# A change to a kernel

A Trainium2 kernel in Tile for eight cores. Each change is traced through the code before it is run; then its result is given, and at the end why.

## The inputs

From the reference program:

~~~python
D_MODEL = 2048
BATCH = 1
SEQ = 256
DEPTH = 2
RMS_EPS = 1e-6
GLA_WIDTH = D_MODEL // 2
GLA_HEADS = 4
GLA_KEY_WIDTH = GLA_WIDTH // 2
GLA_DK = GLA_KEY_WIDTH // GLA_HEADS
GLA_DV = GLA_WIDTH // GLA_HEADS
GLA_GATE_RANK = 16
GLA_GATE_TAU = 16.0
GLA_CHUNK = 64
GLA_SPLITS = (GLA_KEY_WIDTH, GLA_KEY_WIDTH, GLA_WIDTH, GLA_WIDTH, GLA_GATE_RANK)
GLA_COLS = sum(GLA_SPLITS)
RWKV_WIDTH = D_MODEL - GLA_WIDTH
RWKV_HEAD = 64
RWKV_HEADS = RWKV_WIDTH // RWKV_HEAD
RWKV_DECAY_LORA = max(32, int(round(1.8 * RWKV_WIDTH ** 0.5 / 32)) * 32)
RWKV_AAA_LORA = max(32, int(round(1.8 * RWKV_WIDTH ** 0.5 / 32)) * 32)
RWKV_GATE_LORA = max(32, int(round(0.6 * RWKV_WIDTH ** 0.8 / 32)) * 32)
RWKV_SPLITS = (RWKV_WIDTH, RWKV_WIDTH, RWKV_WIDTH, RWKV_DECAY_LORA, RWKV_AAA_LORA, RWKV_GATE_LORA)
RWKV_COLS = sum(RWKV_SPLITS)
RWKV_LN_EPS = RWKV_HEAD * 1e-5
MIX_IN_COLS = GLA_COLS + RWKV_COLS
MOBA_HEADS = 16
MOBA_HD = D_MODEL // MOBA_HEADS
MOBA_BLOCK = 256
~~~

## The kernel

This version passes the check below. Parts that the changes do not touch are left out, as marked.

~~~python
import math
import numpy as np
from concourse import mybir
import concourse.bass as bass
AX = ("core_a", "core_b", "hbm")
BF = mybir.dt.bfloat16
F32 = mybir.dt.float32
U16 = mybir.dt.uint16
I32 = mybir.dt.int32
ACT = mybir.ActivationFunctionType
OP = mybir.AluOpType
XY = mybir.AxisListType
PE = mybir.EngineType.PE
ORD = {PE, mybir.EngineType.DVE, mybir.EngineType.Activation, mybir.EngineType.Pool, mybir.EngineType.SP}
G8 = [list(range(8))]
KAPPA = -0.6065306597126334
K2 = 0.5 * KAPPA
SYNC = mybir.DependencyInfo(mybir.DependencyClass.Sync, mybir.DependencyReason.DATA)
NOSYNC = mybir.DependencyInfo(mybir.DependencyClass.NoSync, mybir.DependencyReason.DATA)
def input_shard_spec():
    col = (None, None, AX)
    return {
        "mix_in_w": col, "mix_out_w": col, "attn_out_w": col,
        "ffn_gate_w": col, "ffn_up_w": col, "ffn_down_w": (None, AX, None),
        "norm_ffn": (None, AX), "norm_final": (AX,),
        "rwkv_w0": (None, AX), "rwkv_a0": (None, AX), "rwkv_k_k": (None, AX), "rwkv_k_a": (None, AX),
        "rwkv_ln_w": (None, AX), "rwkv_ln_b": (None, AX), "rwkv_r_k": (None, AX, None),
        "rwkv_w2": col, "rwkv_a2": col, "rwkv_g2": col,
        "gla_gate_w2": (None, None, ("core_a", "core_b")), "gla_gate_b": (None, ("core_a", "core_b")),
        "gla_norm": (None, "hbm"),
    }
EARLY = ("dl", "twa", "sqk", "th", "km", "rn", "kn", "am", "E2")
MERGE = ("n2", "d20", "d21", "d30", "d31", "dl00", "dl01", "dl10", "dl11", "X00", "X01", "X10", "X11")
def const_tables():
# ... lines 35 to 39 left out
    def blk(b):
        return (i[:, None] // b == i[None, :] // b).astype(np.float32)
# ... lines 42 to 50 left out
    D = (s - (t + 128)).astype(np.float32)
    M = np.where(D <= 0, 0.0, -1e30).astype(np.float32)
# ... lines 53 to 59 left out
class Lanes:
    LAT = 0.12
    def __init__(self):
        self.free, self.tok, self.lock, self.gens = {}, {}, {}, []
    def add(self, prio, gen, at=0.0):
        self.gens.append([prio, gen, at, None, None])
        self.step(self.gens[-1], None)
    def step(self, g, val):
        try:
            g[3] = g[1].send(val)
        except StopIteration:
            g[3] = "end"
    def settle(self):
        moved = True
        while moved:
            moved = False
            for g in sorted(self.gens, key=lambda g: (g[2], g[0])):
                r = g[3]
# ... lines 78 to 82 left out
                        continue
                    g[2] = max([g[2]] + [self.tok[t] for t in r[1:]])
                elif r[0] == "S":
                    if r[1][:2] in ("oA","h0","h1","P1","gu","dn","oT","r0","r1","kT"): print("TOK", r[1], round(24.2+g[2] + (r[2] if len(r) > 2 else 0.0),1))
                    self.tok[r[1]] = g[2] + (r[2] if len(r) > 2 else 0.0)
                elif r[0] == "L":
                    if any(self.lock.get(n) is None and n in self.lock for n in r[1:]):
                        continue
                    for n in r[1:]:
                        g[2] = max(g[2], self.lock.get(n, 0.0))
                        self.lock[n] = None
                elif r[0] == "U":
                    for n in r[1:]:
                        self.lock[n] = g[2]
                elif r[0] == "P":
                    g[0] = r[1]
                else:
                    continue
                moved = True
                self.step(g, None)
    def run(self):
        while True:
# ... lines 105 to 108 left out
            for g in self.gens:
                if g[3][0] != "E":
                    continue
                for e, d in g[3][1]:
                    c.append((max(g[2] - (self.LAT if e == g[4] == "T" else 0), self.free.get(e, 0.0)), g[0], e, d, g))
            assert c, ("stuck", [(g[0], g[3]) for g in self.gens])
            best = min(c, key=lambda x: x[:2])
            for x in c:
                if x[1] < best[1] and x[2] == best[2] and x[0] < best[0] + (1.0 if best[1] > 8.5 else 0.6) * best[3]:
                    best = x
            s, _, e, d, g = best
            self.free[e] = s + d
            g[2] = s + d + self.LAT
            g[4] = e
            self.step(g, e)
def E_(*opts):
    return ("E", [(opts[i], opts[i + 1]) for i in range(0, len(opts), 2)])
def kernel(tc, ins, outs):
    import ml_dtypes
# ... lines 128 to 134 left out
    V, S, T, GP = nc.vector, nc.scalar, nc.tensor, nc.gpsimd
    dma = nc.sync.dma_start
    NCB = cb_np.shape[1]
    with tc.sbuf_pool(name="wp", bufs=1) as wp, tc.sbuf_pool(name="sb", bufs=1) as sb, \
# ... lines 139 to 142 left out
        def ov(h, region, shape, dt, name):
            n = int(np.prod(shape[1:])) * (4 if dt == F32 else 2)
            o = bump.get((h, region), 6688 if region == "m" else 0)
            bump[(h, region)] = o + (n + 31) // 32 * 32
            return (mx0, mx1)[h].tile(shape, dt, name=name, offset=o)
        later_tiles = {}
        def lt(h, shape, dt, name):
            if (h, name) not in later_tiles:
                later_tiles[(h, name)] = ov(h, "l", shape, dt, f"{name}_l{h}")
            return later_tiles[(h, name)]
        def pt(name, bank):
            return psp.tile([128, 512], F32, name=name, tag=f"{bank}_{half[0]}")
        def ptb(name, bank):
            return psp.tile([128, 8, 128], BF, name=name, tag=f"{bank}_{half[0]}")
        def mm(out, lhsT, rhs, start=True, stop=True):
            return T.matmul(out, lhsT, rhs, start=start, stop=stop)
        def rsqrt_mean(y, ss, n, eps, nm):
            t = sb.tile([128, 2], F32, name="nt_" + nm)
            V.tensor_scalar(t[:, 0:1], ss, 0.5 / n, 0.5 * eps, OP.mult, OP.add)
            V.tensor_scalar(y.bitcast(I32), t[:, 0:1].bitcast(I32), -0.5, 1597463007.0 - 2.0 ** 22, OP.mult, OP.add)
            for _ in range(2):
                V.scalar_tensor_tensor(t[:, 1:2], y, t[:, 0:1], y, OP.mult, OP.mult)
                V.scalar_tensor_tensor(y, t[:, 1:2], 1.5, y, OP.subtract, OP.mult)
        g2 = nc.gpsimd.dma_start
        idt = sb.tile([128, 128], BF, name="idt")
        pr0 = sb.tile([16, 128], BF, name="pr0")
        x_sb = [sb.tile([128, 2048], BF, name=f"x_sb{h}", tag=f"t1{h}") for h in range(2)]
        wm = wp.tile([128, 16, 806], BF, name="wm", tag="w_a")
        def ld_wm(a, b):
            dma(out=wm[:, a:b, :], in_=ins["mix_in_w"][0, a * 128:b * 128, :].rearrange("(k p) c -> p k c", p=128))
        q2 = nc.scalar.dma_start
        pr = sb.tile([12, 128], BF, name="pr")
        q2(out=idt[:], in_=id_d[:, :])
        dma(out=x_sb[0][:, 0:1024], in_=ins["x"][0, 0:128, 0:1024])
        q2(out=pr0[:], in_=ins["norm_mix"][0, :].rearrange("(k p) -> k p", p=128))
        ld_wm(0, 2)
        dma(out=x_sb[0][:, 1024:2048], in_=ins["x"][0, 0:128, 1024:2048])
# ... lines 180 to 184 left out
        dma(out=x_sb[1][:], in_=ins["x"][0, 128:256, :])
        ident = idt[:]
        lw2 = sb.tile([128, 5, 128], BF, name="lw2")
# ... lines 188 to 194 left out
        cb = sb.tile([128, NCB], BF, name="cb")
        dma(out=cb[:], in_=cb_d[:, :])
        dma(out=lw2[:, 2, :], in_=ins["rwkv_g2"][0, 0:128, :])
        dma(out=lw2[96:128, 3, :], in_=ins["rwkv_g2"][0, 128:160, :])
        pr2 = sb.tile([6, 128], BF, name="pr2")
        dma(out=pr2[0:2, :], in_=ins["norm_mix"][1, bass.ds(pid * 256, 256)].rearrange("(k p) -> k p", p=128))
        dma(out=pr2[2:6, :], in_=ins["norm_ffn"][:, :].rearrange("l (k p) -> (l k) p", p=128))
        fb = sb.tile([128, 640], BF, name="fb")
        dma(out=fb[:, 0:128], in_=ins["rwkv_ln_w"][0:1, :].to_broadcast([128, 128]))
        dma(out=fb[:, 128:256], in_=ins["rwkv_ln_b"][0:1, :].to_broadcast([128, 128]))
        dma(out=fb[:, 256:384], in_=ins["gla_norm"][0:1, :].to_broadcast([128, 128]))
        flight = []
        def wdma(out, in_, gate=None):
            i = dma(out=out, in_=in_)
            if gate:
                tc.add_manual_dep(i.ins, pins[gate].ins.name, SYNC, reason="gate")
            n = 3 if len(flight) < 20 else 2
            if len(flight) >= 3:
                tc.add_manual_dep(i.ins, flight[-n].ins.name, SYNC, reason="throttle")
            elif flight_gate:
                tc.add_manual_dep(i.ins, flight_gate[0].ins.name, SYNC, reason="gate")
            flight.append(i)
        flight_gate = []
        wmo = wp.tile([128, 16, 256], BF, name="wmo", tag="w_o")
        wg, wu = [[[[None] * 4 for j in range(2)] for l in range(2)] for _ in range(2)]
        wd = [None, None]
        def load_mo():
            for c in range(4):
                wdma(wmo[:, 4 * c:4 * c + 4, :], ins["mix_out_w"][0, c * 512:(c + 1) * 512, :].rearrange("(k p) c -> p k c", p=128))
        def load_gu(l, a=0, b=8, gate=None):
            for j in range(2):
                nj, c0 = 384 - 64 * j, j * 384
                for c in range(4):
                    if not a <= 4 * j + c < b:
                        continue
                    for t, w_, nm in ((wg, "ffn_gate_w", "g"), (wu, "ffn_up_w", "u")):
                        t[l][j][c] = wp.tile([128, 4, nj], BF, name=f"w{nm}{l}{j}{c}", tag=f"w_{nm}{j}{c}")
                        wdma(t[l][j][c][:], ins[w_][l, c * 512:(c + 1) * 512, c0:c0 + nj].rearrange("(k p) c -> p k c", p=128), gate)
                        gate = None
        def load_dn(l):
            wd[l] = wp.tile([128, 6, 2048], BF, name=f"wd{l}", tag="w_a")
            for k in range(5):
                wdma(wd[l][:, k, :], ins["ffn_down_w"][l, k * 128:(k + 1) * 128, :], {(0, 0): "se00", (1, 0): "dn10"}.get((l, k)))
            wdma(wd[l][0:64, 5, :], ins["ffn_down_w"][l, 640:704, :])
        half[0] = 0
        S.preload_act_table_set("exp_and_others")
        p0 = ptb("p0", "b")
        T.transpose(p0[:, 0, 0:16], pr0[:, :], ident[0:16, 0:16])
        pb0 = sb.tile([128, 16], BF, name="pb0")
        V.tensor_copy(pb0[:], p0[:, 0, 0:16])
        hres = [sb.tile([128, 2, 128], F32, name=f"hres{h}") for h in range(2)]
        Pgb = wp.tile([128, 2, 8, 806], BF, name="Pgb", tag="w_p")
        Pg = [Pgb[:, h, :, :] for h in range(2)]
        xgb = sb.tile([128, 2, 16, 128], BF, name="xgb", tag="t2")
        pps, sss, pk_ = {}, {}, {}
        def x_tr(h, c):
            half[0] = h
            p = ptb(f"xt{h}{c}", f"c{c}")
            for k in range(8):
                T.transpose(p[:, k, :], x_sb[h][:, (8 * c + k) * 128:(8 * c + k + 1) * 128], ident)
            for a in (0, 4):
                k = 8 * c + a
                V.tensor_tensor(xgb[:, h, k:k + 4, :], p[:, a:a + 4, :], pb0[:, k:k + 4].unsqueeze(2).to_broadcast([128, 4, 128]), OP.mult)
        def x_ss(h):
            ss = sss[h] = sb.tile([128, 2], F32, name=f"ssx{h}")
            sq = (mx0, mx1)[h].tile([128, 2048], BF, name=f"sqx{h}", offset=2048)
            S.activation(sq[:], x_sb[h][:], ACT.Square, accum_out=ss[:, 0:1])
            rsqrt_mean(ss[:, 1:2], ss[:, 0:1], 2048, 1e-6, f"x{h}")
            half[0] = h
            pps[h] = [pt(f"pp{h}{j}", "bg"[j]) for j in range(2)]
        def proj_k(h, k):
            for j in range(2):
                i = mm(pps[h][j][:, 0:403], xgb[:, h, k, :], wm[:, k, j * 403:(j + 1) * 403], k == 0, k == 15)
                if j == 0:
                    pk_[h, k] = i
        def proj_send(h):
            ss, pp = sss[h], pps[h]
            po = (mx0, mx1)[h].tile([128, 806], BF, name=f"po{h}", offset=6144)
            S.activation(po[:, 0:403], pp[0][:, 0:403], ACT.Copy, scale=ss[:, 1:2])
            i = V.tensor_scalar(po[:, 403:806], pp[1][:, 0:403], ss[:, 1:2], None, OP.mult)
            if h == 0:
                flight_gate.append(i)
                load_mo()
                load_gu(0, 0, 2)
            with tc.collective(replica_groups=G8, shared_outs=[Pg[h]], sems=1, stream=f"s{h}") as cc:
                i = cc.remote_dma_broadcast_einops(Pg[h], po[:], remote_sem=cc.sems[0], repeat="R p f -> S p R f")
                cc.wait_inc(cc.sems[0], i, acquire=[Pg[h]])
        def own_x(h):
            half[0] = h
            p = ptb(f"xr{h}", "g")
            for c in range(2):
                T.transpose(p[:, c, :], x_sb[h][:, bass.ds(pid * 256 + c * 128, 128)], ident)
            S.copy(hres[h][:], p[:, 0:2, :])
            if h == 0:
                T.transpose(p[:, 2, 0:6], pr2[:, :], ident[0:6, 0:6])
                V.tensor_copy(pf[:, 0:5], p[:, 2, 0:5])
                V.tensor_copy(pf[:, 17:18], p[:, 2, 5:6])
# ... lines 292 to 301 left out
        pf = sb.tile([128, 28], F32, name="pf")
        def params():
            yield E_("T", 0.1)
            half[0] = 0
            psw = ptb("psw", "c0")
            i = T.transpose(psw[:, 0, 0:12], pr[:, :], ident[0:12, 0:12])
            tc.add_manual_dep(i.ins, pk_[0, 15].ins.name, NOSYNC, reason="order")
            yield E_("V", 0.6)
            V.tensor_copy(pf[:, 5:17], psw[:, 0, 0:12])
            V.tensor_scalar(pf[:, 18:20], pf[:, 11:13], 0.5, None, OP.mult)
            V.tensor_scalar(pf[:, 20:21], pf[:, 14:15], 0.5, None, OP.mult)
            V.tensor_scalar(pf[:, 21:22], pf[:, 14:15], -0.5, 1.0, OP.mult, OP.add)
            V.tensor_scalar(rkb[:], cb[:, C_HM:C_HM + 2], pf[:, 15:16], None, OP.mult)
# ... lines 315 to 317 left out
        V.memset(pf[:, 25:26], -0.5)
        V.memset(pf[:, 26:27], 0.5)
        V.memset(pf[:, 27:28], 64e-5)
        gc16 = sb.tile([128, 2], F32, name="gc16")
        V.memset(gc16[:, 0:1], -1.0 / 16)
        V.memset(gc16[:, 1:2], 1.0 / 16)
        rkb = sb.tile([128, 2], BF, name="rkb")
        ones_t = sb.tile([128, 128], F32, name="ones_t")
# ... lines 326 to 332 left out
        trw = [sb.tile([128, 6, 132], BF, name=f"trw{h}") for h in range(2)]
        V.memset(trw[0][:, :, 0:1], 0.0)
        attm_ = [sb.tile([128, 128], BF, name=f"attm{h}") for h in range(2)]
        sc4_ = [[sb.tile([128, 4, 128], BF, name=f"sc4{h}{j}") for j in range(2)] for h in range(2)]
        nd1_ = [sb.tile([128, 2, 128], BF, name=f"nd1{h}") for h in range(2)]
        CS_ = [sb.tile([128, 129], F32, name=f"CS{h}") for h in range(2)]
        for h in range(2):
# ... lines 340 to 343 left out
            V.memset(CS_[h][:, 0:1], 0.0)
        lns, tanhs, pins, later, steps = {}, {}, {}, [], {}
        class Half:
            pass
# ... lines 348 to 353 left out
            def w(shape, dt, nm):
                reg = "e" if nm in EARLY else "t" if nm in MERGE else "m"
                if nm not in made:
                    made[nm] = ov(h, reg, shape, dt, f"{nm}_{h}")
                return made[nm]
# ... lines 359 to 367 left out
        def bank(h):
            return {b: f"{b}{h}" for b in ("c0", "c1", "b", "g")}
        def shift(h, j):
            c = ctx[h]
            V.scalar_tensor_tensor(c.lr[:, j, :], c.dl[:, j, :], pf[:, 5 + j:6 + j], c.tr[:, j, 1:129], OP.mult, OP.add)
        def shift_pool(h, j):
            c = ctx[h]
            o = c.lr[:, j, :]
            GP.tensor_tensor(o, c.tr[:, j, 0:128], c.tr[:, j, 1:129], OP.subtract)
            GP.tensor_scalar(o, o, pf[:, 5 + j:6 + j], None, OP.mult)
            GP.tensor_tensor(o, o, c.tr[:, j, 1:129], OP.add)
        def seed(y, v):
            V.tensor_scalar(y.bitcast(I32), v.bitcast(I32), -0.5, 1597463007.0 - 2.0 ** 22, OP.mult, OP.add)
        def newton(y, v, t, d):
            for _ in range(2):
                yield E_("V", d)
                V.tensor_tensor(t, y, y, OP.mult)
                yield E_("V", d)
                V.tensor_tensor(t, t, v, OP.mult)
                yield E_("V", d)
                V.scalar_tensor_tensor(y, t, 1.5, y, OP.subtract, OP.mult)
        def proj_b():
            half[0] = 1
            yield E_("T", 0.9)
            x_tr(1, 0)
            yield E_("T", 0.9)
            x_tr(1, 1)
            yield ("W", "xgb")
            for k in range(16):
                yield E_("T", 0.42)
                proj_k(1, k)
            yield ("S", "proj1")
        def proj_b_out():
            yield ("W", "proj1")
            yield E_("S", 0.5)
            yield E_("V", 0.55)
            yield E_("G", 0.8)
            proj_send(1)
            yield ("S", "P1", 6.8)
        def xgb_clock():
            yield ("S", "xgb", 1.7)
# ... lines 409 to 564 left out
        def g_gate(h):
            c, k_ = ctx[h], bank(h)
            P = c.P
# ... lines 568 to 626 left out
        def evac(h, j, small):
            if h == 0:
                return E_("S", 0.16) if small and j == 0 else E_("S", 0.28) if j == 0 else E_("V", 0.2) if small else E_("V", 0.34)
            return E_("S", 0.16, "V", 0.2) if small else E_("S", 0.28, "V", 0.34)
        def cp(e, dst, src):
            return (S.copy if e == "S" else V.tensor_copy)(dst, src)
        def g_head(h, j):
            c, k_ = ctx[h], bank(h)
            def grow(name, d, parts, extra=None):
                half[0] = h
                p = pt(name, f"c{j}")
                v = p[:, 0:384].rearrange("p (a t) -> p a t", a=3)
                mm(v[:, 0:2, :], ident, d, True, False)
                for a_ in range(2):
                    mm(v[:, a_, :], parts[a_][0], parts[a_][1], False, a_ == 1)
                if extra:
                    mm(v[:, 2, :], extra[0], extra[1])
                return v
# ... lines 645 to 660 left out
            for l in range(4):
# ... lines 662 to 665 left out
                X = c.w([128, 128], BF, f"X{l % 2}{j}")
# ... lines 667 to 686 left out
        def g_side(h):
            c, k_ = ctx[h], bank(h)
            yield ("W", f"tr{h}")
            if h == 0:
                yield ("W", "P1")
            yield E_("G", 1.35)
            shift_pool(h, 2)
            yield ("S", f"lr2{h}")
            yield ("W", f"fk{h}")
            yield E_("G", 0.38)
            GP.tensor_tensor(c.rkk[:], c.lr[:, 0, :], c.fk[:], OP.mult)
            yield ("S", f"rkk{h}")
        def g_edone(h):
            yield ("W", f"psc{h}", f"th1{h}")
            yield ("S", f"edone{h}")
        def g_side2(h):
# ... lines 703 to 746 left out
            BB = c.BB = c.w([128, 128], F32, "BB")
            LG = c.LG = c.w([128, 128], F32, "LG")
# ... lines 749 to 782 left out
        def g_tail(h):
# ... lines 784 to 792 left out
            U = c.U = c.w([128, 128], BF, "U")
# ... lines 794 to 850 left out
        def g_state(h):
# ... lines 852 to 859 left out
            srw = sb.tile([128, 128], F32, name="srw")
# ... lines 861 to 865 left out
        def g_gla(h):
            c, k_ = ctx[h], bank(h)
            P = c.P
            og_ = P[:, bass.ds(pid * 128 + 2048, 128)]
            yield ("W", f"az{h}")
            yield from gla_body(h, c, k_, P)
        def g_gq(h):
            c = ctx[h]
            og_ = c.P[:, bass.ds(pid * 128 + 2048, 128)]
            yield ("W", f"gq{h}", "P1", *(("h00",) if h else ()))
            yield E_("G", 0.25)
            GP.tensor_scalar(c.gq[:], c.gq[:], 0.5, 0.5, OP.mult, OP.add)
            yield E_("G", 0.38)
            GP.tensor_tensor(c.gq[:], c.gq[:], og_, OP.mult)
            yield E_("G", 0.38)
            GP.tensor_tensor(c.gq[:], c.gq[:], fb[:, 256:384], OP.mult)
            yield ("S", f"gqd{h}")
        def gla_body(h, c, k_, P):
# ... lines 884 to 945 left out
            if h == 0:
# ... lines 947 to 960 left out
                sgl = sb.tile([128, 256], F32, name="sgl")
# ... lines 962 to 966 left out
        def g_post(h):
# ... lines 968 to 981 left out
            if h == 1:
                osb_l.append(sb.tile([128, 2, 2048], BF, name="o_sb", tag="t2"))
                yield ("S", "osb")
            yield from g_send(h, 2)
            yield ("W", "ldgu1")
            yield from g_ffn(h, 1)
            yield from g_fin(h)
        def g_loads():
            yield ("W", "h00")
# ... lines 991 to 996 left out
            make_bias()
            yield ("S", "bias")
            yield ("W", "gu00", "gu10")
            load_gu(1)
# ... lines 1001 to 1004 left out
        def g_ffn(h, l):
            p = BASE[h]
            n = 2 * l
            yield ("P", FP[h] + 2 * l)
            yield ("L", f"c0{h}", f"c1{h}")
            lanes.add(p - 0.1, g_rstd(h, True), lanes.tok[f"h{h}{n}"])
            yield from gu(h, l, 0, 0, 16)
            yield ("W", f"r{h}{n}")
            p = BASE[h]
            lanes.add(p - 0.1, g_silu(h, 0), lanes.free["T"])
            lanes.add(p - 0.1, g_atr0(h, l), lanes.free["T"])
            yield ("L", f"b{h}", f"g{h}")
            yield from gu(h, l, 1, 0, 16)
            yield ("S", f"gu{h}{l}")
            p = BASE[h]
            lanes.add(p - 0.1, g_silu(h, 1), lanes.free["T"])
            lanes.add(p - 0.1, g_atr1(h, l), lanes.free["T"])
            yield ("W", f"at0{h}{l}", f"lddn{l}")
            yield ("L", f"c1{h}")
            yield E_("T", 0.8)
            dn(h, l, 0, 0, 3)
            yield ("W", f"at1{h}{l}")
            for q in range(4):
                if q == 0:
                    yield E_("T", 0.9)
                    dn(h, l, 0, 3, 6)
                else:
                    yield ("L", ("c1", "b", "g", "c1")[q] + str(h))
                    yield E_("T", 0.8)
                    dn(h, l, q, 0, 3)
                    yield E_("T", 0.9)
                    dn(h, l, q, 3, 6)
                p = BASE[h]
                lanes.add(p - 0.1, g_dcopy(h, l, q), lanes.free["T"])
            yield ("S", f"dn{h}{l}")
            yield ("P", BASE[h])
            yield ("W", f"dc{h}{l}0", f"dc{h}{l}1", f"dc{h}{l}2", f"dc{h}{l}3")
            yield E_("G", 2.6)
            a2a(h, zr[h], zt[h])
            yield ("L", f"c0{h}")
            yield E_("T", 1.06)
            zsum(h, l)
            if l == 0:
                yield E_("V", 0.4)
                V.tensor_tensor(hres[h][:], phs[h][:, 0:256].rearrange("p (c t) -> p c t", c=2), hres[h][:], OP.add)
                yield ("U", f"c0{h}")
                yield from g_send(h, 1)
        def g_atr0(h, l):
            yield ("W", f"act0{h}{l}")
            yield ("L", f"c0{h}")
            yield E_("T", 0.2)
            atr(h, 0)
            yield E_("S", 0.36)
            atr_c(h, 0)
            yield ("S", f"at0{h}{l}")
        def g_atr1(h, l):
            yield ("W", f"act1{h}{l}")
            yield E_("T", 0.2)
            atr(h, 1)
            yield E_("S", 0.26)
            atr_c(h, 1)
            yield E_("V", 0.13)
            atr_c(h, 2)
            yield ("U", f"c0{h}")
            yield ("S", f"at1{h}{l}")
        def g_dcopy(h, l, q):
            e = yield E_("S", 0.48, "V", 0.6)
            dcopy(h, q, e)
            yield ("U", ("c1", "b", "g", "c1")[q] + str(h))
            yield ("S", f"dc{h}{l}{q}")
        def g_attn(h):
            p = BASE[h]
            yield ("W", "ldat", "bias")
            yield ("L", f"c0{h}", f"c1{h}")
            lanes.add(p - 0.1, g_rstd(h, False), lanes.tok[f"h{h}1"])
            for k in range(16):
                yield E_("T", 0.4)
# ... lines 1082 to 1085 left out
            pqk, pvv = ast[h]
            r = rs_[h]
            qk = lt(h, [128, 512], BF, "qk")
            yield E_("S", 0.36)
            S.activation(qk[:, 0:256], pqk[:, 0:256], ACT.Copy, scale=r[:, 1:2])
            yield E_("V", 0.36)
            V.tensor_scalar(qk[:, 256:512], pqk[:, 256:512], r[:, 1:2], None, OP.mult)
# ... lines 1093 to 1143 left out
        def g_logits(h, nk):
            yield E_("T", 0.14 * (h + 1))
            half[0] = h
            qT = lt(h, [128, 2, 128], BF, "qT")
            pl = pt(f"pl{h}", "g")
            plv = pl[:].rearrange("p (j s) -> p j s", j=2)
            for j in range(2):
                mm(plv[:, j, 0:nk], qT[:, j, :], kT[:, j, 0:nk])
            return plv
        def g_vcopy(h):
            yield E_("S", 0.36, "V", 0.36)
            S.activation(vT[h][:], ast[h][1][:, 0:256], ACT.Copy, scale=rs_[h][:, 1:2])
            yield ("U", f"c1{h}")
            yield ("S", f"v{h}")
        def g_res_tok(h):
            yield ("L", f"g{h}")
            idf_t = lt(h, [128, 128], F32, "idf")
            yield E_("V", 0.16)
            V.tensor_copy(idf_t[:], ident)
            hb = lt(h, [128, 2, 128], F32, "htok")
            yield E_("T", 0.45)
            half[0] = h
# ... lines 1166 to 1173 left out
        def g_fin(h):
            p = BASE[h]
            half[0] = h
            yield ("W", f"htok{h}")
            hf = lt(h, [128, 256], F32, "hf")
            sqf = lt(h, [128, 256], BF, "sqh")
            ssf = sb.tile([128, 1], F32, name=f"ssf{h}")
            yield E_("V", 0.36)
            V.tensor_tensor(hf[:], phs[h][:, 0:256], hts[h][:].rearrange("p c t -> p (c t)"), OP.add)
            yield ("U", f"c0{h}")
            yield E_("S", 0.4)
            S.activation(sqf[:], hf[:], ACT.Square, accum_out=ssf[:])
            yield E_("V", 0.3)
            V.tensor_tensor(pay[h][:, 0:256], hf[:], fb[:, 384:640], OP.mult)
            yield E_("V", 0.2)
            hi_lo(h, ssf[:])
            yield E_("G", 2.5)
            gather(h, hAll[h][:], pay[h][:])
            yield from g_rstd(h, False)
            yield ("W", "osb")
            r = rs_[h]
            o = osb_l[0]
            def v(a, b):
                return o[:, h, a * 256:b * 256].rearrange("p (r f) -> p r f", r=b - a)
            yield E_("S", 0.8)
            S.activation(v(0, 3), hAll[h][:, 0:3, 0:256], ACT.Copy, scale=r[:, 1:2])
            nc.scalar.dma_start(out=outs[0][0, h * 128:(h + 1) * 128, 0:768], in_=o[:, h, 0:768])
            yield E_("V", 0.8)
            V.tensor_scalar(v(3, 8), hAll[h][:, 3:8, 0:256], r[:, 1:2], None, OP.mult)
            dma(out=outs[0][0, h * 128:(h + 1) * 128, 768:2048], in_=o[:, h, 768:2048])
        BASE, FP = [9, 1], [9, 5]
        make_b = []
        bias = sb.tile([128, 2, 256], F32, name="bias")
        def make_bias():
            cf = lt(0, [128, 512], F32, "cf")
            slo = sb.tile([128, 2], F32, name="slo")
            g2(out=cf[:], in_=cf_d[:, 0:512])
            g2(out=slo[:], in_=sl_d[bass.ds(pid, 1), :].to_broadcast([128, 2]))
            g2(out=fb[:, 384:640], in_=ins["norm_final"][:].unsqueeze(0).to_broadcast([128, 256]))
            for j in range(2):
                i = V.scalar_tensor_tensor(bias[:, j, :], cf[:, 0:256], slo[:, j:j + 1], cf[:, 256:512], OP.mult, OP.add)
        def gather(h, dst, src):
            with tc.collective(replica_groups=G8, shared_outs=[dst], sems=1, stream=f"s{h}") as cc:
                i = cc.remote_dma_broadcast_einops(dst, src, remote_sem=cc.sems[0], repeat="R p f -> S p R f")
                cc.wait_inc(cc.sems[0], i, acquire=[dst])
        def a2a(h, dst, src):
            with tc.collective(replica_groups=G8, shared_outs=[dst], sems=1, stream=f"s{h}") as cc:
                i = cc.remote_dma_broadcast_einops(dst, src, remote_sem=cc.sems[0], rearrange="R p S f -> S p R f")
                cc.wait_inc(cc.sems[0], i, acquire=[dst])
        oTt = [sb.tile([128, 2, 128], BF, name=f"oT{h}") for h in range(2)]
        oAllb = sb.tile([128, 2, 8, 256], BF, name="oAllb", tag="t2")
        oAll = [oAllb[:, h, :, :] for h in range(2)]
        pay = [sb.tile([128, 258], BF, name=f"pay{h}") for h in range(2)]
        hAll = [lt(h, [128, 8, 258], BF, "hAll") for h in range(2)]
        zrt = [sb.tile([128, 8, 256], BF, name=f"zr{h}", tag=f"t1{h}") for h in range(2)]
        zt_ = [lt(h, [128, 8, 256], BF, "zt") for h in range(2)]
        zt = [zt_[h][:] for h in range(2)]
        zr = [zrt[h][:] for h in range(2)]
        def hi_lo(h, ss):
            V.tensor_copy(pay[h][:, 256:257], ss)
            V.tensor_tensor(pay[h][:, 257:258], ss, pay[h][:, 256:257], OP.subtract)
        def gcols(stage):
            return ((2, 3), (0, 1), (4, 17))[stage]
        phs = {}
        def now(gen):
            for _ in gen:
                pass
        def g_send(h, stage):
            sqh = lt(h, [128, 256], BF, "sqh")
            g = gcols(stage)
            yield E_("S", 0.32)
            S.activation(sqh[:].rearrange("p (c t) -> p c t", c=2), hres[h][:], ACT.Square)
            for c in range(2):
                yield E_("V", 0.2)
                V.tensor_scalar(pay[h][:, c * 128:(c + 1) * 128], hres[h][:, c, :], pf[:, g[c]:g[c] + 1], None, OP.mult)
            yield ("L", f"b{h}")
            yield E_("T", 0.1)
            half[0] = h
            p = pt(f"pss{h}", "b")
            for c in range(2):
                mm(p[:, 0:1], sqh[:, c * 128:(c + 1) * 128], one_b, c == 0, c == 1)
            yield E_("V", 0.1)
            V.tensor_copy(pay[h][:, 256:257], p[:, 0:1])
            yield E_("V", 0.1)
            pins[f"se{h}{stage}"] = V.tensor_tensor(pay[h][:, 257:258], p[:, 0:1], pay[h][:, 256:257], OP.subtract)
            yield ("U", f"b{h}")
            yield E_("G", 2.5)
            gather(h, hAll[h][:], pay[h][:])
            yield ("S", f"h{h}{stage}")
        def og(h):
            gather(h, oAll[h], oTt[h][:].rearrange("p c t -> p (c t)"))
        def g_op(h, wo, mixer_order, cost=1.06):
            yield ("L", f"c0{h}", f"c1{h}")
            ps_ = []
            for c in range(2):
# ... lines 1269 to 1271 left out
                for n in range(16):
                    R, cc_ = n // 2, n % 2
                    kt_ = cc_ * 8 + R if mixer_order else 2 * R + cc_
                    i = mm(ps_[c][:, 0:128], wo[:, kt_, c * 128:(c + 1) * 128], oAll[h][:, R, cc_ * 128:(cc_ + 1) * 128], n == 0, n == 15)
                    pins.setdefault(f"op{h}", i)
            for c in range(2):
                yield E_("V", 0.2)
                V.tensor_tensor(hres[h][:, c, :], ps_[c][:, 0:128], hres[h][:, c, :], OP.add)
                yield ("U", f"c{c}{h}")
        rs_ = {}
        def g_rstd(h, f):
            r = rs_[h] = sb.tile([128, 4], F32, name=f"r{h}")
            t = sb.tile([128, 2], F32, name=f"nt_r{h}")
            yield E_("V", 0.1)
            V.reduce_sum(r[:, 0:1], hAll[h][:, :, 256:258], axis=XY.XY)
            yield E_("V", 0.1)
            V.tensor_scalar(t[:, 0:1], r[:, 0:1], 0.5 / 2048, 0.5e-6, OP.mult, OP.add)
            yield E_("V", 0.1)
            seed(r[:, 1:2], t[:, 0:1])
            for _ in range(2):
                yield E_("V", 0.13)
                V.scalar_tensor_tensor(t[:, 1:2], r[:, 1:2], t[:, 0:1], r[:, 1:2], OP.mult, OP.mult)
                yield E_("V", 0.1)
                V.scalar_tensor_tensor(r[:, 1:2], t[:, 1:2], 1.5, r[:, 1:2], OP.subtract, OP.mult)
            if f:
                yield E_("V", 0.1)
                V.tensor_scalar(r[:, 2:3], r[:, 1:2], 0.5, None, OP.mult)
                yield E_("V", 0.1)
                V.tensor_tensor(r[:, 3:4], r[:, 2:3], r[:, 1:2], OP.mult)
            yield ("S", f"r{h}{rs_.setdefault(('n', h), 0)}")
            rs_["n", h] += 1
        fst = {}
        def gu(h, l, j, k0, k1):
            half[0] = h
            if k0 == 0:
                fst[h, "gu", j] = (pt(f"pgt{h}", ("c0", "b")[j]), pt(f"pup{h}", ("c1", "g")[j]))
            pgt, pup = fst[h, "gu", j]
            js = slice(j * 384, 384 + j * 320)
            nj = 384 - 64 * j
            for k in range(k0, k1):
                xT = hAll[h][:, k // 2, (k % 2) * 128:(k % 2) * 128 + 128]
                yield E_("T", 0.2 - 0.03 * j)
                i = mm(pgt[:, 0:nj], xT, wg[l][j][k // 4][:, k % 4, :], k == 0, k == 15)
                pins.setdefault(f"ff{h}{l}", i)
                if k == j == 0:
                    yield ("S", f"ff{h}{l}")
                yield E_("T", 0.2 - 0.03 * j)
                mm(pup[:, 0:nj], xT, wu[l][j][k // 4][:, k % 4, :], k == 0, k == 15)
        def g_silu(h, j):
            sn = rs_["sl", h, j] = rs_.get(("sl", h, j), -1) + 1
            act = lt(h, [128, 704], BF, "act")
            sgt = lt(h, [128, 704], F32, "sgt")
            r = rs_[h]
            pgt, pup = fst[h, "gu", j]
            js = slice(j * 384, 384 + j * 320)
            nj = 384 - 64 * j
            yield E_("S", 0.44)
            S.activation(sgt[:, js], pgt[:, 0:nj], ACT.Tanh, scale=r[:, 2:3])
            yield E_("V", 0.45)
            V.scalar_tensor_tensor(sgt[:, js], sgt[:, js], 1.0, pgt[:, 0:nj], OP.add, OP.mult)
            yield ("U", (f"c0{h}", f"b{h}")[j])
            yield E_("V", 0.5)
            V.scalar_tensor_tensor(act[:, js], pup[:, 0:nj], r[:, 3:4], sgt[:, js], OP.mult, OP.mult)
            yield ("U", (f"c1{h}", f"g{h}")[j])
            yield ("S", f"act{j}{h}{sn}")
        def atr(h, j):
            half[0] = h
            act = lt(h, [128, 704], BF, "act")
            if j == 0:
                fst[h, "at"] = ptb(f"pact{h}", "c0")
            pat_ = fst[h, "at"]
            aT = lt(h, [128, 6, 128], BF, "aT")
            for k in range(3 * j, 3 * j + 3):
                n = 128 if k < 5 else 64
                T.transpose(pat_[0:n, k, :], act[:, k * 128:k * 128 + n], ident)
        def atr_c(h, j):
            pat_ = fst[h, "at"]
            aT = lt(h, [128, 6, 128], BF, "aT")
            if j == 0:
                S.copy(aT[:, 0:3, :], pat_[:, 0:3, :])
            elif j == 1:
                S.copy(aT[:, 3:5, :], pat_[:, 3:5, :])
            else:
                V.tensor_copy(aT[0:64, 5, :], pat_[0:64, 5, :])
        def dn(h, l, q, a=0, b=6):
            half[0] = h
            aT = lt(h, [128, 6, 128], BF, "aT")
            if a == 0:
                fst[h, q] = pt(f"pdn{h}{q}", ("c1", "b", "g", "c1")[q])
            p = fst[h, q]
            with tc.manual_schedule(engines={PE}):
                for k in range(a, b):
                    n = 128 if k < 5 else 64
                    pins[f"dn{h}{l}"] = mm(p[:], aT[0:n, k, :], wd[l][0:n, k, q * 512:(q + 1) * 512], k == 0, k == 5)
        def dcopy(h, q, e):
            zv = zt[h].rearrange("p s f -> p (s f)")
            p = fst[h, q]
            if e == "S":
                S.copy(zv[:, q * 512:(q + 1) * 512], p[:])
            else:
                V.tensor_copy(zv[:, q * 512:(q + 1) * 512], p[:])
        def zsum(h, l):
            half[0] = h
            ph = phs[h] = pt(f"ph{h}", "c0")
            with tc.manual_schedule(engines={PE}):
                if l == 0:
                    for c in range(2):
                        for R in range(8):
                            mm(ph[:, c * 128:(c + 1) * 128], zr[h][:, R, c * 128:(c + 1) * 128], ident, R == 0, R == 7)
                else:
                    for R in range(8):
                        mm(ph[:, 0:256], ident, zr[h][:, R, :], R == 0, R == 7)
        kT = sb.tile([128, 2, 256], BF, name="kT")
        vT = [sb.tile([128, 256], BF, name=f"vT{h}") for h in range(2)]
        ast = {}
        def qkv(h, k0, k1):
            half[0] = h
            if k0 == 0:
                ast[h] = (pt(f"pqk{h}", "c0"), pt(f"pvv{h}", "c1"))
            pqk, pvv = ast[h]
            with tc.manual_schedule(engines={PE}):
                for k in range(k0, k1):
                    xT = hAll[h][:, k // 2, (k % 2) * 128:(k % 2) * 128 + 128]
                    i = mm(pqk[:], xT, wqkv[:, k, 0:2, :].rearrange("p a c -> p (a c)"), k == 0, k == 15)
                    pins.setdefault(f"qk{h}", i)
                    mm(pvv[:, 0:256], xT, wqkv[:, k, 2, :], k == 0, k == 15)
        def pqt(h):
            half[0] = h
            qk = lt(h, [128, 512], BF, "qk")
            pq = ptb(f"pqT{h}", "b")
            for j in range(4):
                T.transpose(pq[:, j, :], qk[:, j * 128:(j + 1) * 128], ident)
            return pq
        def ppt(h):
            half[0] = h
            pe_ = lt(h, [128, 2, 256], BF, "pe_")
            dg = lt(h, [128, 2, 128], BF, "dg")
            pp_ = pt(f"ppt{h}", "b")[:].rearrange("p (a t) -> p a t", a=4)
            n = 0
            for j in range(2):
                for b in range(h + 1):
                    mm(pp_[:, n, :], pe_[:, j, b * 128:(b + 1) * 128], dg[:, j, :])
                    n += 1
            return pp_, n
        def poa(h):
            half[0] = h
            pT = lt(h, [128, 4, 128], BF, "pT")
            po = pt(f"poa{h}", "c0")
            n = 0
            with tc.manual_schedule(engines={PE}):
                for j in range(2):
                    for b in range(h + 1):
                        mm(po[:, j * 128:(j + 1) * 128], vT[b][:, j * 128:(j + 1) * 128], pT[:, n, :], b == 0, b == h)
                        n += 1
            return po
        hts = {}
        wqkv = wao = None
        def load_attn():
            nonlocal wqkv
            wqkv = wp.tile([128, 16, 3, 256], BF, name="wqkv", tag="w_p")
            for c in range(4):
                for j in range(3):
                    wdma(wqkv[:, 4 * c:4 * c + 4, j, :],
                         ins["attn_qkv_w"][0, c * 512:(c + 1) * 512, bass.ds(pid * 256 + j * 2048, 256)].rearrange("(k p) c -> p k c", p=128), "se10" if c == j == 0 else None)
        def load_ao():
            nonlocal wao
            wao = wp.tile([128, 16, 256], BF, name="wao", tag="w_o2")
            for c in range(4):
                wdma(wao[:, 4 * c:4 * c + 4, :], ins["attn_out_w"][0, c * 512:(c + 1) * 512, :].rearrange("(k p) c -> p k c", p=128))
# ... lines 1441 to 1466 left out
~~~

## The check

Each version is built for the chip and then run in the instruction-level simulator with its race detector on. The run must end, and the outputs must be finite and agree with the reference within bounds. A version can fail by a data race, a semaphore race, a deadlock, NaN or inf, wrong values, a read of memory that it has not written, or a refusal by the build. The simulator fills memory that was never written with NaN and refuses most reads of bytes that still belong to an earlier tile. Tile gives a tile its slot at its first write; tiles of one tag take their slots in the order in which the code first writes them, while other ready work may be reordered; a deadlock over slots is found when the kernel is built.

## Change 1, to the kernel above

~~~diff
--- before.py
+++ after.py
@@ -114,7 +114,7 @@
             assert c, ("stuck", [(g[0], g[3]) for g in self.gens])
             best = min(c, key=lambda x: x[:2])
             for x in c:
-                if x[1] < best[1] and x[2] == best[2] and x[0] < best[0] + (1.0 if best[1] > 8.5 else 0.6) * best[3]:
+                if x[1] < best[1] and x[2] == best[2] and x[0] < best[0] + 0.6 * best[3]:
                     best = x
             s, _, e, d, g = best
             self.free[e] = s + d
@@ -236,6 +236,7 @@
             for k in range(5):
                 wdma(wd[l][:, k, :], ins["ffn_down_w"][l, k * 128:(k + 1) * 128, :], {(0, 0): "se00", (1, 0): "dn10"}.get((l, k)))
             wdma(wd[l][0:64, 5, :], ins["ffn_down_w"][l, 640:704, :])
+            wdma(wd[l][64:128, 5, :], ins["ffn_down_w"][l, 576:640, :])
         half[0] = 0
         S.preload_act_table_set("exp_and_others")
         p0 = ptb("p0", "b")
@@ -318,6 +319,8 @@
         V.memset(pf[:, 25:26], -0.5)
         V.memset(pf[:, 26:27], 0.5)
         V.memset(pf[:, 27:28], 64e-5)
+        epst = sb.tile([128, 1], F32, name="epst")
+        V.memset(epst[:], 1e-6)
         gc16 = sb.tile([128, 2], F32, name="gc16")
         V.memset(gc16[:, 0:1], -1.0 / 16)
         V.memset(gc16[:, 1:2], 1.0 / 16)
@@ -1005,6 +1008,9 @@
         def g_ffn(h, l):
             p = BASE[h]
             n = 2 * l
+            if l == 0:
+                yield E_("V", 0.1)
+                V.memset(lt(h, [128, 768], BF, "act")[:, 704:768], 0.0)
             yield ("P", FP[h] + 2 * l)
             yield ("L", f"c0{h}", f"c1{h}")
             lanes.add(p - 0.1, g_rstd(h, True), lanes.tok[f"h{h}{n}"])
@@ -1021,23 +1027,27 @@
             lanes.add(p - 0.1, g_atr1(h, l), lanes.free["T"])
             yield ("W", f"at0{h}{l}", f"lddn{l}")
             yield ("L", f"c1{h}")
-            yield E_("T", 0.8)
-            dn(h, l, 0, 0, 3)
+            for k in (0, 2):
+                yield E_("T", 0.53)
+                dn(h, l, 0, k, k + 2)
             yield ("W", f"at1{h}{l}")
             for q in range(4):
                 if q == 0:
-                    yield E_("T", 0.9)
-                    dn(h, l, 0, 3, 6)
+                    yield E_("T", 0.53)
+                    dn(h, l, 0, 4, 6)
                 else:
                     yield ("L", ("c1", "b", "g", "c1")[q] + str(h))
                     yield E_("T", 0.8)
                     dn(h, l, q, 0, 3)
-                    yield E_("T", 0.9)
+                    yield E_("T", 0.8)
                     dn(h, l, q, 3, 6)
                 p = BASE[h]
                 lanes.add(p - 0.1, g_dcopy(h, l, q), lanes.free["T"])
             yield ("S", f"dn{h}{l}")
             yield ("P", BASE[h])
+            if h == l == 1:
+                yield E_("S", 1.28)
+                S.preload_act_table_set("natural_log_exp_and_others")
             yield ("W", f"dc{h}{l}0", f"dc{h}{l}1", f"dc{h}{l}2", f"dc{h}{l}3")
             yield E_("G", 2.6)
             a2a(h, zr[h], zt[h])
@@ -1052,9 +1062,9 @@
         def g_atr0(h, l):
             yield ("W", f"act0{h}{l}")
             yield ("L", f"c0{h}")
-            yield E_("T", 0.2)
+            yield E_("T", 0.27)
             atr(h, 0)
-            yield E_("S", 0.36)
+            yield E_("S", 0.48)
             atr_c(h, 0)
             yield ("S", f"at0{h}{l}")
         def g_atr1(h, l):
@@ -1063,8 +1073,6 @@
             atr(h, 1)
             yield E_("S", 0.26)
             atr_c(h, 1)
-            yield E_("V", 0.13)
-            atr_c(h, 2)
             yield ("U", f"c0{h}")
             yield ("S", f"at1{h}{l}")
         def g_dcopy(h, l, q):
@@ -1177,30 +1185,38 @@
             yield ("W", f"htok{h}")
             hf = lt(h, [128, 256], F32, "hf")
             sqf = lt(h, [128, 256], BF, "sqh")
-            ssf = sb.tile([128, 1], F32, name=f"ssf{h}")
             yield E_("V", 0.36)
             V.tensor_tensor(hf[:], phs[h][:, 0:256], hts[h][:].rearrange("p c t -> p (c t)"), OP.add)
             yield ("U", f"c0{h}")
             yield E_("S", 0.4)
-            S.activation(sqf[:], hf[:], ACT.Square, accum_out=ssf[:])
+            S.activation(sqf[:], hf[:], ACT.Square, accum_out=pay[h][:, 256:258].bitcast(F32))
             yield E_("V", 0.3)
             V.tensor_tensor(pay[h][:, 0:256], hf[:], fb[:, 384:640], OP.mult)
-            yield E_("V", 0.2)
-            hi_lo(h, ssf[:])
             yield E_("G", 2.5)
             gather(h, hAll[h][:], pay[h][:])
-            yield from g_rstd(h, False)
+            if h == 0:
+                yield from g_rstd(h, False)
+                r = rs_[h]
+            else:
+                r = sb.tile([128, 4], F32, name="rfin")
+                yield E_("V", 0.1)
+                V.reduce_sum(r[:, 0:1], hAll[h][:, :, 256:258].bitcast(F32), axis=XY.XY)
+                yield E_("S", 0.2)
+                S.activation(r[:, 2:3], r[:, 0:1], ACT.Ln, scale=1.0 / 2048, bias=epst[:])
+                yield E_("S", 0.2)
+                S.activation(r[:, 1:2], r[:, 2:3], ACT.Exp, scale=-0.5)
             yield ("W", "osb")
-            r = rs_[h]
             o = osb_l[0]
             def v(a, b):
                 return o[:, h, a * 256:b * 256].rearrange("p (r f) -> p r f", r=b - a)
-            yield E_("S", 0.8)
-            S.activation(v(0, 3), hAll[h][:, 0:3, 0:256], ACT.Copy, scale=r[:, 1:2])
-            nc.scalar.dma_start(out=outs[0][0, h * 128:(h + 1) * 128, 0:768], in_=o[:, h, 0:768])
-            yield E_("V", 0.8)
-            V.tensor_scalar(v(3, 8), hAll[h][:, 3:8, 0:256], r[:, 1:2], None, OP.mult)
-            dma(out=outs[0][0, h * 128:(h + 1) * 128, 768:2048], in_=o[:, h, 768:2048])
+            yield E_("S", 0.9)
+            for a, b in ((0, 1), (1, 3)):
+                S.activation(v(a, b), hAll[h][:, a:b, 0:256], ACT.Copy, scale=r[:, 1:2])
+                nc.scalar.dma_start(out=outs[0][0, h * 128:(h + 1) * 128, a * 256:b * 256], in_=o[:, h, a * 256:b * 256])
+            yield E_("V", 0.9)
+            for a, b in ((3, 5), (5, 8)):
+                V.tensor_scalar(v(a, b), hAll[h][:, a:b, 0:256], r[:, 1:2], None, OP.mult)
+                dma(out=outs[0][0, h * 128:(h + 1) * 128, a * 256:b * 256], in_=o[:, h, a * 256:b * 256])
         BASE, FP = [9, 1], [9, 5]
         make_b = []
         bias = sb.tile([128, 2, 256], F32, name="bias")
@@ -1229,9 +1245,6 @@
         zt_ = [lt(h, [128, 8, 256], BF, "zt") for h in range(2)]
         zt = [zt_[h][:] for h in range(2)]
         zr = [zrt[h][:] for h in range(2)]
-        def hi_lo(h, ss):
-            V.tensor_copy(pay[h][:, 256:257], ss)
-            V.tensor_tensor(pay[h][:, 257:258], ss, pay[h][:, 256:257], OP.subtract)
         def gcols(stage):
             return ((2, 3), (0, 1), (4, 17))[stage]
         phs = {}
@@ -1253,9 +1266,7 @@
             for c in range(2):
                 mm(p[:, 0:1], sqh[:, c * 128:(c + 1) * 128], one_b, c == 0, c == 1)
             yield E_("V", 0.1)
-            V.tensor_copy(pay[h][:, 256:257], p[:, 0:1])
-            yield E_("V", 0.1)
-            pins[f"se{h}{stage}"] = V.tensor_tensor(pay[h][:, 257:258], p[:, 0:1], pay[h][:, 256:257], OP.subtract)
+            pins[f"se{h}{stage}"] = V.tensor_copy(pay[h][:, 256:258].bitcast(F32), p[:, 0:1])
             yield ("U", f"b{h}")
             yield E_("G", 2.5)
             gather(h, hAll[h][:], pay[h][:])
@@ -1283,7 +1294,7 @@
             r = rs_[h] = sb.tile([128, 4], F32, name=f"r{h}")
             t = sb.tile([128, 2], F32, name=f"nt_r{h}")
             yield E_("V", 0.1)
-            V.reduce_sum(r[:, 0:1], hAll[h][:, :, 256:258], axis=XY.XY)
+            V.reduce_sum(r[:, 0:1], hAll[h][:, :, 256:258].bitcast(F32), axis=XY.XY)
             yield E_("V", 0.1)
             V.tensor_scalar(t[:, 0:1], r[:, 0:1], 0.5 / 2048, 0.5e-6, OP.mult, OP.add)
             yield E_("V", 0.1)
@@ -1306,53 +1317,50 @@
             if k0 == 0:
                 fst[h, "gu", j] = (pt(f"pgt{h}", ("c0", "b")[j]), pt(f"pup{h}", ("c1", "g")[j]))
             pgt, pup = fst[h, "gu", j]
-            js = slice(j * 384, 384 + j * 320)
-            nj = 384 - 64 * j
             for k in range(k0, k1):
                 xT = hAll[h][:, k // 2, (k % 2) * 128:(k % 2) * 128 + 128]
-                yield E_("T", 0.2 - 0.03 * j)
-                i = mm(pgt[:, 0:nj], xT, wg[l][j][k // 4][:, k % 4, :], k == 0, k == 15)
-                pins.setdefault(f"ff{h}{l}", i)
-                if k == j == 0:
-                    yield ("S", f"ff{h}{l}")
-                yield E_("T", 0.2 - 0.03 * j)
-                mm(pup[:, 0:nj], xT, wu[l][j][k // 4][:, k % 4, :], k == 0, k == 15)
+                for p, w_ in ((pgt, wg), (pup, wu)):
+                    yield E_("T", 0.1 if j else 0.265)
+                    w0, w1 = (w_[l][jj][k // 4][:, k % 4, :] for jj in range(2))
+                    if j == 0:
+                        i = mm(p[:, 0:384], xT, w0, k == 0, k == 15)
+                        mm(p[:, 384:512], xT, w1[:, 0:128], k == 0, k == 15)
+                        if k == 0 and w_ is wg:
+                            pins[f"ff{h}{l}"] = i
+                            yield ("S", f"ff{h}{l}")
+                    else:
+                        mm(p[:, 0:192], xT, w1[:, 128:320], k == 0, k == 15)
         def g_silu(h, j):
             sn = rs_["sl", h, j] = rs_.get(("sl", h, j), -1) + 1
-            act = lt(h, [128, 704], BF, "act")
+            act = lt(h, [128, 768], BF, "act")
             sgt = lt(h, [128, 704], F32, "sgt")
             r = rs_[h]
             pgt, pup = fst[h, "gu", j]
-            js = slice(j * 384, 384 + j * 320)
-            nj = 384 - 64 * j
-            yield E_("S", 0.44)
+            js = slice(j * 512, 512 + j * 192)
+            nj = 512 - 320 * j
+            yield E_("S", 0.25 if j else 0.55)
             S.activation(sgt[:, js], pgt[:, 0:nj], ACT.Tanh, scale=r[:, 2:3])
-            yield E_("V", 0.45)
+            yield E_("V", 0.25 if j else 0.6)
             V.scalar_tensor_tensor(sgt[:, js], sgt[:, js], 1.0, pgt[:, 0:nj], OP.add, OP.mult)
             yield ("U", (f"c0{h}", f"b{h}")[j])
-            yield E_("V", 0.5)
+            yield E_("V", 0.3 if j else 0.68)
             V.scalar_tensor_tensor(act[:, js], pup[:, 0:nj], r[:, 3:4], sgt[:, js], OP.mult, OP.mult)
             yield ("U", (f"c1{h}", f"g{h}")[j])
             yield ("S", f"act{j}{h}{sn}")
         def atr(h, j):
             half[0] = h
-            act = lt(h, [128, 704], BF, "act")
+            act = lt(h, [128, 768], BF, "act")
             if j == 0:
                 fst[h, "at"] = ptb(f"pact{h}", "c0")
             pat_ = fst[h, "at"]
             aT = lt(h, [128, 6, 128], BF, "aT")
-            for k in range(3 * j, 3 * j + 3):
-                n = 128 if k < 5 else 64
-                T.transpose(pat_[0:n, k, :], act[:, k * 128:k * 128 + n], ident)
+            for k in range(4 * j, 4 + 2 * j):
+                T.transpose(pat_[:, k, :], act[:, k * 128:(k + 1) * 128], ident)
         def atr_c(h, j):
             pat_ = fst[h, "at"]
             aT = lt(h, [128, 6, 128], BF, "aT")
-            if j == 0:
-                S.copy(aT[:, 0:3, :], pat_[:, 0:3, :])
-            elif j == 1:
-                S.copy(aT[:, 3:5, :], pat_[:, 3:5, :])
-            else:
-                V.tensor_copy(aT[0:64, 5, :], pat_[0:64, 5, :])
+            js = slice(4 * j, 4 + 2 * j)
+            S.copy(aT[:, js, :], pat_[:, js, :])
         def dn(h, l, q, a=0, b=6):
             half[0] = h
             aT = lt(h, [128, 6, 128], BF, "aT")
@@ -1361,8 +1369,7 @@
             p = fst[h, q]
             with tc.manual_schedule(engines={PE}):
                 for k in range(a, b):
-                    n = 128 if k < 5 else 64
-                    pins[f"dn{h}{l}"] = mm(p[:], aT[0:n, k, :], wd[l][0:n, k, q * 512:(q + 1) * 512], k == 0, k == 5)
+                    pins[f"dn{h}{l}"] = mm(p[:], aT[:, k, :], wd[l][:, k, q * 512:(q + 1) * 512], k == 0, k == 5)
         def dcopy(h, q, e):
             zv = zt[h].rearrange("p s f -> p (s f)")
             p = fst[h, q]
~~~

### Trace

1. Hunks in order.
 - `Lanes.run`: the slack factor becomes a flat 0.6.
 - `load_dn`: one extra DMA into `wd[l][64:128, 5, :]`.
 - New `epst` [128,1], set to 1e-6.
 - `g_ffn`: zeroes `act[:, 704:768]` when l is 0, splits `dn(q=0)` into k 0-1, 2-3 and 4-5, and adds a table preload when `h == l == 1`.
 - `g_atr0`/`g_atr1`: new costs; the third `atr_c` call goes.
 - `g_fin`: `accum_out` goes straight to `pay`, half 1 gets an Ln/Exp rstd in `rfin`, and the output goes out in four pieces.
 - `hi_lo` is removed. `g_send` writes one fp32 into `pay[:, 256:258]`. `g_rstd` reduces an fp32 view.
 - `gu`: pass 0 fills 512 columns of banks c0/c1 with two matmuls per k; pass 1 puts 192 columns in banks b/g.
 - `g_silu`, `atr`, `atr_c`, `dn`: reshaped to 512/192 columns and six full blocks of 128.

2. `Lanes`: only the order of picks changes. The token and lock logic shown is untouched, and Tile makes the semaphores from the traced accesses. `run` and `settle` are partly left out, so whether any pick gets stuck cannot be read in full; the printed tie-break only chooses among ready candidates in `c`.

3. `load_dn`: rows 64..127 of block 5 receive ffn_down rows 576..639, which are finite (and already in block 4 too). Does the duplicate spoil the sum? `dn` at k=5 now uses `aT[:, 5, :]` on 128 partitions, whose partitions 64..127 are the transpose of `act[:, 704:768]`. Those columns come from `V.memset(lt(h, [128, 768], BF, "act")[:, 704:768], 0.0)`, traced at the start of l=0 for each half. `g_silu` writes 0:512 and then `slice(512, 704)`, so the zeros last into l=1; `lt` hands each name its own range in region "l". Zero times a finite weight adds nothing, and this closes.

4. The `act` shape: every printed `lt(..., "act")` asks for 768, and the first caller fixes the shape. Growth is 128 bytes per half; the total cannot be formed.

5. `atr`: j=0 covers range(0,4), j=1 covers range(4,6). `atr_c` slices are 0:4 and 4:6, copied by ScalarE. `dn(h,l,0,0,2)` and `(2,4)` run after `at0` and need aT 0..3; `(4,6)` runs after `at1`. `fst[h, 0]` is made at a=0. The start flag is at k=0 and the stop flag at k=5, one group over the whole bank c1. Each needed block has been written before its reader.

6. The statistic: `pay` cols 256:258 lie at byte 512, a multiple of 4. In `hAll` the row pitch is 516 bytes, so R=1 is at 1028 and R=7 at 4124, all multiples of 4. `.bitcast(F32)` of [128,8,2] gives [128,8,1]. Both producers (`g_send`, `g_fin`) now write fp32, and both readers (`g_rstd`, the h=1 branch) read fp32. The gather moves bytes as bf16 to bf16. The formats agree. No printed caller of `hi_lo` remains.

7. `g_fin` for h=1: `r[:, 0:1]` by reduce, `r[:, 2:3]` = Ln(sum/2048 + 1e-6), `r[:, 1:2]` = Exp(-0.5·that), written before the output scaling reads it. `epst` is memset early. The skipped token would be `r13`; `g_ffn` waits only for `r{h}0` and `r{h}2`. The output pieces 0:256, 256:768, 768:1280, 1280:2048 cover 2048 columns. The Trainium skill names natural_log_exp_and_others as holding both functions, so the preload fits.

8. `gu` weights: pass 0 now reads `wg[l][1][k // 4]` and `wu[l][1][...]` as well. For l=1, `load_gu(1)` follows `gu00` and `gu10`, both after pass 1, and `g_post` waits for `ldgu1`. For l=0 the loads past `load_gu(0, 0, 2)` are in left-out lines, so nothing can be concluded there. Widths: w1 is 320 wide, 128 + 192 = 320, and pass 0 ends at column 512, which is exactly one 2 KiB bank.

9. `gu` accumulation, j=0. Can two groups be open in one bank? For each k and p the lines are:
 `mm(p[:, 0:384], xT, w0, k == 0, k == 15)`
 `mm(p[:, 384:512], xT, w1[:, 0:128], k == 0, k == 15)`
 Both outputs are the same `pt` tile, [128,512] fp32, one bank, all four quadrants. `mm` passes `start` straight to `T.matmul`.
 - k=0, first matmul, start: the bank's bits are cleared, columns 0..383 are written, and their bits set.
 - k=0, second matmul, start: by the Trainium skill's PSUM page, a first_mm clears the written bits over the whole 2 KiB bank in the quadrants it writes, data kept. So bits 0..383 are cleared, and columns 384..511 are written and set.
 - k=1, first matmul, no start: bits 0..383 are clear, so the product overwrites the k=0 partial sum. Second matmul: its bits are set, so it adds.
 - k=8: no start on either; bits are set everywhere and both add.
 - k=15: the same, and the sums end.
 Columns 0..383 therefore hold k=1..15 only; columns 384..511 hold all sixteen. Gate and up both lose the k=0 block in their own banks (c0 and c1), for each half and each layer.

10. Could scheduling rescue it? TensorE completes matmuls in issue order, and both matmuls of k=0 are traced before any of k=1. Even with the second start placed earlier, at k=0, the first matmul's own start would clear the other group's columns instead, and then that group's k=0 block would be lost. Whichever starts last wins, so one group loses its first term on any order that keeps each group's own k=0 first and the two starts ahead of the k=1 matmuls. The groups of the older code, such as `zsum` with its c loop outside R, finish one group before the next starts, so they do not meet this.

11. Size of the error: 384 of 704 hidden columns on each core miss 128 of 2048 contraction rows in both gate and up. The lost term is a sixteenth of the sum, about a quarter in RMS for independent terms, and it enters a product. All values are finite and written, as the overwritten data is ordinary. On a chip the damage flows through `dn`, the residual and the second layer to the output. The exact bounds are not printed, but such an error is far above bf16 rounding.

12. Pass 1: `mm(p[:, 0:192], xT, w1[:, 128:320], ...)` has a single group per bank in b and g. Locks: c0 is freed by `g_silu` after its second read, c1 after the third, and `g_atr0` and `dn` take them after that. No collision there.

13. Weighing: the one certain fault is the second start in the same bank in `gu`, met in the first feed-forward of either half. The stored-act padding, the fp32 view and the Ln/Exp path close. No NaN source was found, and the l=0 load order stays unseen. The forecast is a run that ends with finite outputs disagreeing with the reference.

Verdict before the run: it gives wrong values (chance of passing: 8 in 100).

### Result

The version produced NaN or inf.

~~~text
concourse.bass_interp.WorkerFailure: Worker process crashed during simulation: 5 (exit code 1), 7 (exit code 1)
Worker 5 raised bass_rust.NonfiniteError: pay0_312 has 1 nan elements, 0.0030281007751937986%
(The other workers' errors are in this exception's `raised`, and on stderr.)
~~~

## Trying a fix

Worker 5 reports one NaN in `pay0_312`. The 0.003028% is 1 of 128 * 258 = 33024, so the tile is `pay[0]`. `accum_out=pay[h][:, 256:258].bitcast(F32)` and the `tensor_copy` in `g_send` store fp32 bits in two bf16 elements. A low half such as 0x7F81 is a bf16 NaN, although the fp32 value is finite; `gather` takes `pay` as bf16. The trace's step 6 passed this. The message names no send, and is cut for worker 7. The payload needs two true bf16 values: a rounded sum and its remainder, in both producers, and bf16 sums in both readers. Step 9's second start in `gu` also needs mending: finish one column group before the other starts.

~~~diff
--- before.py
+++ after.py
@@ -1190,7 +1190,11 @@
             yield ("U", f"c0{h}")
             yield E_("S", 0.4)
-            S.activation(sqf[:], hf[:], ACT.Square, accum_out=pay[h][:, 256:258].bitcast(F32))
+            ssf = rs_[h][:, 0:1]
+            S.activation(sqf[:], hf[:], ACT.Square, accum_out=ssf)
             yield E_("V", 0.3)
             V.tensor_tensor(pay[h][:, 0:256], hf[:], fb[:, 384:640], OP.mult)
+            yield E_("V", 0.2)
+            V.tensor_copy(pay[h][:, 256:257], ssf)
+            V.tensor_tensor(pay[h][:, 257:258], ssf, pay[h][:, 256:257], OP.subtract)
             yield E_("G", 2.5)
             gather(h, hAll[h][:], pay[h][:])
@@ -1201,5 +1205,5 @@
                 r = sb.tile([128, 4], F32, name="rfin")
                 yield E_("V", 0.1)
-                V.reduce_sum(r[:, 0:1], hAll[h][:, :, 256:258].bitcast(F32), axis=XY.XY)
+                V.reduce_sum(r[:, 0:1], hAll[h][:, :, 256:258], axis=XY.XY)
                 yield E_("S", 0.2)
                 S.activation(r[:, 2:3], r[:, 0:1], ACT.Ln, scale=1.0 / 2048, bias=epst[:])
@@ -1267,5 +1271,7 @@
                 mm(p[:, 0:1], sqh[:, c * 128:(c + 1) * 128], one_b, c == 0, c == 1)
             yield E_("V", 0.1)
-            pins[f"se{h}{stage}"] = V.tensor_copy(pay[h][:, 256:258].bitcast(F32), p[:, 0:1])
+            V.tensor_copy(pay[h][:, 256:257], p[:, 0:1])
+            yield E_("V", 0.1)
+            pins[f"se{h}{stage}"] = V.tensor_tensor(pay[h][:, 257:258], p[:, 0:1], pay[h][:, 256:257], OP.subtract)
             yield ("U", f"b{h}")
             yield E_("G", 2.5)
@@ -1295,5 +1301,5 @@
             t = sb.tile([128, 2], F32, name=f"nt_r{h}")
             yield E_("V", 0.1)
-            V.reduce_sum(r[:, 0:1], hAll[h][:, :, 256:258].bitcast(F32), axis=XY.XY)
+            V.reduce_sum(r[:, 0:1], hAll[h][:, :, 256:258], axis=XY.XY)
             yield E_("V", 0.1)
             V.tensor_scalar(t[:, 0:1], r[:, 0:1], 0.5 / 2048, 0.5e-6, OP.mult, OP.add)
@@ -1318,17 +1324,22 @@
                 fst[h, "gu", j] = (pt(f"pgt{h}", ("c0", "b")[j]), pt(f"pup{h}", ("c1", "g")[j]))
             pgt, pup = fst[h, "gu", j]
-            for k in range(k0, k1):
-                xT = hAll[h][:, k // 2, (k % 2) * 128:(k % 2) * 128 + 128]
-                for p, w_ in ((pgt, wg), (pup, wu)):
-                    yield E_("T", 0.1 if j else 0.265)
-                    w0, w1 = (w_[l][jj][k // 4][:, k % 4, :] for jj in range(2))
-                    if j == 0:
-                        i = mm(p[:, 0:384], xT, w0, k == 0, k == 15)
-                        mm(p[:, 384:512], xT, w1[:, 0:128], k == 0, k == 15)
-                        if k == 0 and w_ is wg:
-                            pins[f"ff{h}{l}"] = i
-                            yield ("S", f"ff{h}{l}")
-                    else:
-                        mm(p[:, 0:192], xT, w1[:, 128:320], k == 0, k == 15)
+            last = [None, None]
+            for part in ((0, 1) if j == 0 else (2,)):
+                for k in range(k0, k1):
+                    xT = hAll[h][:, k // 2, (k % 2) * 128:(k % 2) * 128 + 128]
+                    for m, (p, w_) in enumerate(((pgt, wg), (pup, wu))):
+                        yield E_("T", (0.2, 0.065, 0.1)[part])
+                        w = w_[l][min(part, 1)][k // 4][:, k % 4, :]
+                        if part == 0:
+                            i = last[m] = mm(p[:, 0:384], xT, w, k == 0, k == 15)
+                            if k == m == 0:
+                                pins[f"ff{h}{l}"] = i
+                                yield ("S", f"ff{h}{l}")
+                        elif part == 1:
+                            i = mm(p[:, 384:512], xT, w[:, 0:128], k == 0, k == 15)
+                            if k == 0:
+                                tc.add_manual_dep(i.ins, last[m].ins.name, NOSYNC, reason="order")
+                        else:
+                            mm(p[:, 0:192], xT, w[:, 128:320], k == 0, k == 15)
         def g_silu(h, j):
             sn = rs_["sl", h, j] = rs_.get(("sl", h, j), -1) + 1
~~~

Both payload columns now hold finite bf16 values, and the two reductions add matching pairs. In `gu` the second start clears bits only after the first group's sixteen terms have ended, held there by a dependency, so no term is lost. No tile is added: `rs_[h]` column 0 carries the final sum. The remaining risks are the changed lane order meeting left-out code and the Ln/Exp or padded-act path hiding another fault. A pass is the likelier outcome. Chance of passing: 70 in 100.

The patched version was refused by the build.

~~~text
ValueError: add_manual_dep: a NoSync edge I-1168 (traced at kernel.py:158) -> I-1165 (traced at kernel.py:158) (reason: order) is not allowed inside a manual_schedule() region
~~~

### A second try, on top of the first

The run shows that the first try's patch fell short: its own `tc.add_manual_dep(i.ins, last[m].ins.name, NOSYNC, reason="order")` in `gu` was refused. The build stopped before simulation, so the cause given for the NaN is neither confirmed nor refuted. The message names the edge I-1168 to I-1165 with reason `order`, and says that a NoSync edge is not allowed inside `manual_schedule()`. Line 158 is likely the `T.matmul` return in `mm`. The `gu` matmuls are thus traced inside such a region, likely opened in left-out lines with `ORD`, which contains `PE`; there the traced order is the queue order. The loops already trace all sixteen matmuls on columns 0:384 before the start on 384:512. The edge is redundant, so the repair removes it together with `last`, and keeps the rest.

~~~diff
--- before.py
+++ after.py
@@ -1324,5 +1324,4 @@
                 fst[h, "gu", j] = (pt(f"pgt{h}", ("c0", "b")[j]), pt(f"pup{h}", ("c1", "g")[j]))
             pgt, pup = fst[h, "gu", j]
-            last = [None, None]
             for part in ((0, 1) if j == 0 else (2,)):
                 for k in range(k0, k1):
@@ -1332,12 +1331,10 @@
                         w = w_[l][min(part, 1)][k // 4][:, k % 4, :]
                         if part == 0:
-                            i = last[m] = mm(p[:, 0:384], xT, w, k == 0, k == 15)
+                            i = mm(p[:, 0:384], xT, w, k == 0, k == 15)
                             if k == m == 0:
                                 pins[f"ff{h}{l}"] = i
                                 yield ("S", f"ff{h}{l}")
                         elif part == 1:
-                            i = mm(p[:, 384:512], xT, w[:, 0:128], k == 0, k == 15)
-                            if k == 0:
-                                tc.add_manual_dep(i.ins, last[m].ins.name, NOSYNC, reason="order")
+                            mm(p[:, 384:512], xT, w[:, 0:128], k == 0, k == 15)
                         else:
                             mm(p[:, 0:192], xT, w[:, 128:320], k == 0, k == 15)
~~~

Removing the edge removes the refused call, and the manual region keeps each 384-column group complete before the second start in its bank. The payload stays two finite bf16 values. Slot release and the Ln/Exp path have not been run in the patched version. A fault hidden so far is possible; a pass remains likelier. Chance of passing: 73 in 100.

The patched version passed the check.

The pass bears out the two-bf16 payload as the cure for the NaN; the patched version was not run on a chip. It gives up the single fp32 store, and in `gu` the interleaving of the two column groups. No run tested the `gu` hunk alone, so the need for it is not proven. That `ORD` opens the manual region is a guess at left-out lines; the refusal itself shows such a region.

## Why change 1 failed

The deciding rule comes from the message's `NonfiniteError`: the check inspects the source that a send like this gather reads, in the dtype of the view it is read through; `pay` is `[128, 258], BF`, and the gather reads `pay[h][:]` with no bitcast, so as bf16. The low 16 bits of an fp32 sum are close to arbitrary, and about 1 pattern in 258 is a bf16 NaN. Before the change, a rounded bf16 sum and its bf16 remainder filled the two columns.

For `gu`, the Trainium skill's page "PSUM — Partial Sum Buffer" gives the rule: a start clears the written bits of the whole bank in the quadrants written. The older `gu` kept one group in each bank.

On a chip only the checker would object to this NaN: the gather is a bf16-to-bf16 push without a cast, and its receivers reread the bytes as fp32.

The trace in hindsight. Step 6 went wrong. It closed on "The gather moves bytes as bf16 to bf16. The formats agree." Producer and final reader do agree, but the gather between them reads `pay[h][:]` through a bf16 view, and the check looks for NaN in that read. Writing out the low 16 bits of an fp32 number, with 128 rows in each `pay` tile, would have shown it from the printed lines. Step 13's statement that the fp32 view closes and its "No NaN source was found" fall with it, and so does its forecast of a run that ends with finite outputs: the NaN stopped the run during the simulation.

Steps 9 to 11 named a second fault, two starts in one bank at k == 0. The NaN stopped the first run, so its effect was never seen. The patched version completes the sixteen matmuls on columns 0:384 before the start on 384:512. By the PSUM page the fault would be real on trn2, but no run shows it alone.

To carry over. When a change packs fp32 bits into a bf16 tile that is then sent as bf16, check whether the low half-word can be a NaN or inf pattern under a checker that inspects that read in the dtype of its view, even if every end reader casts back.
